# A change to a kernel

A Trainium2 kernel in Tile for eight cores. Each change is traced through the code before it is run; then its result is given, and at the end why.

## The inputs

From the reference program:

~~~python
D_MODEL = 2048
BATCH = 1
SEQ = 256
DEPTH = 1
N_MIXERS = 2
EXPAND = 2
BRANCH_WIDTH = EXPAND * D_MODEL
SC_WIDTH = 3
LRU_CONV_WIDTH = 4
LRU_HEAD_DIM = 256
LRU_HEADS = BRANCH_WIDTH // LRU_HEAD_DIM
RGLRU_C = 8.0
N_CONV_LAYERS = (DEPTH + 1) // N_MIXERS
N_LRU_LAYERS = DEPTH // N_MIXERS
EPS = 1e-6
kernel_name = "hybrid_shortconv_rglru_adaln"
_drawn_inputs = setup_float32
def setup_float32(seed: int = 0) -> dict:
    key = jax.random.key(0)
    ks = jax.random.split(key, 24)
    D, E, H, Dh = D_MODEL, BRANCH_WIDTH, LRU_HEADS, LRU_HEAD_DIM
    nA, nB = N_CONV_LAYERS, N_LRU_LAYERS
    f32 = jnp.float32
    n = lambda k, shape, s: jax.random.normal(k, shape, f32) * s
    x = jax.random.normal(ks[0], (BATCH, SEQ, D), f32)
    c = jax.random.normal(ks[1], (BATCH, D), f32)
    norm_g = 1.0 + n(ks[2], (DEPTH, D), 0.02)
    ada_w = n(ks[3], (DEPTH, D, 3 * D), 0.5 * D ** -0.5)
    ada_b = n(ks[4], (DEPTH, 3 * D), 0.02)
    sc_w_in = n(ks[5], (nA, D, 4 * E), D ** -0.5)
    sc_conv_w = n(ks[6], (nA, SC_WIDTH, E), SC_WIDTH ** -0.5)
    sc_w_out = n(ks[7], (nA, E, D), E ** -0.5)
    lru_w_in = n(ks[8], (nB, D, 2 * E), D ** -0.5)
    lru_conv_w = n(ks[9], (nB, LRU_CONV_WIDTH, E), LRU_CONV_WIDTH ** -0.5)
    lru_conv_b = n(ks[10], (nB, E), 0.02)
    lru_w_a = n(ks[11], (nB, H, Dh, Dh), Dh ** -0.5)
    lru_b_a = n(ks[12], (nB, H, Dh), 0.02)
    lru_w_x = n(ks[13], (nB, H, Dh, Dh), Dh ** -0.5)
    lru_b_x = n(ks[14], (nB, H, Dh), 0.02)
    a_pow_c = jax.random.uniform(ks[15], (nB, E), f32, minval=0.9, maxval=0.999)
    a0 = a_pow_c ** (1.0 / RGLRU_C)
    lru_lambda = jnp.log(a0) - jnp.log1p(-a0)
    lru_w_out = n(ks[16], (nB, E, D), E ** -0.5)
    final_g = 1.0 + n(ks[17], (D,), 0.02)
    return {
        "x": x, "c": c, "norm_g": norm_g, "ada_w": ada_w, "ada_b": ada_b,
        "sc_w_in": sc_w_in, "sc_conv_w": sc_conv_w, "sc_w_out": sc_w_out,
        "lru_w_in": lru_w_in, "lru_conv_w": lru_conv_w, "lru_conv_b": lru_conv_b,
        "lru_w_a": lru_w_a, "lru_b_a": lru_b_a, "lru_w_x": lru_w_x, "lru_b_x": lru_b_x,
        "lru_lambda": lru_lambda, "lru_w_out": lru_w_out, "final_g": final_g,
    }
def setup_float32(seed=0):
    import zlib
    import numpy as np
    out = dict(_drawn_inputs(seed))
    spreads = {}
    factors = {'norm_g': 5.944, 'ada_b': 2.767, 'final_g': 2.829}
    for name, (base, spread) in spreads.items():
        noise = np.random.default_rng([zlib.crc32(name.encode()), seed]).standard_normal(out[name].shape)
        drawn = base * np.exp(spread * noise) if base else spread * noise
        out[name] = __import__('jax').numpy.asarray(drawn.astype(out[name].dtype))
    for name, factor in factors.items():
        out[name] = (out[name] * factor).astype(out[name].dtype)
    return out
def setup_inputs():
    return {k: jnp.asarray(v).astype(jnp.bfloat16) for k, v in setup_float32(0).items()}
~~~

## The kernel

This version passes the check below.

~~~python
import ml_dtypes
import numpy as np
from concourse import bass, mybir
from concourse.libnrt import PhysicalAddress
from concourse.replica_groups import get_dma_mask_from_physical, logical_to_physical_core_id
BF = mybir.dt.bfloat16
F32 = mybir.dt.float32
ALU = mybir.AluOpType
AF = mybir.ActivationFunctionType
GROUPS = [list(range(8))]
D, S, E = 2048, 256, 4096
KT = D // 128
EPS = 1e-6
CHUNKS = [(0, 4), (4, 8), (8, 12), (12, 16)]
ADA_AFTER = [1, 5, 8]
IN_FLIGHT = 1100 << 10
ALL = ("core_a", "core_b", "hbm")
def input_shard_spec():
    return {
        "c": (None, ALL),
        "ada_w": (None, ALL, None),
        "sc_conv_w": (None, None, ALL),
    }
def kernel(tc, ins, outs):
    nc = tc.nc
    out = outs[0]
    V, A, P, T, SP = nc.vector, nc.scalar, nc.gpsimd, nc.tensor, nc.sync
    bf = lambda a: np.asarray(a, dtype=ml_dtypes.bfloat16)
    r = np.arange(32)
    sel2_d = nc.inline_tensor(bf(r[:, None] % 2 == np.arange(2)[None, :]), name="t_sel2")
    with (
        tc.sbuf_pool(name="sb", bufs=1) as sb,
        tc.psum_pool(name="ps", bufs=1) as ps,
        tc.manual_schedule(),
    ):
        def bank(i, shape, dtype=F32, name=None):
            return ps.tile(shape, dtype, name=name or f"bank{i}", tag=f"b{i}")
        c_rows = sb.tile([2, 128], BF, name="c_rows")
        par_rows = sb.tile([60, 128], BF, name="par_rows")
        ident = sb.tile([128, 128], BF, name="ident")
        identf = sb.tile([128, 128], F32, name="identf")
        onesf = sb.tile([128, 128], F32, name="onesf")
        sel2 = sb.tile([32, 2], BF, name="sel2")
        ones_r = sb.tile([16, 128], BF, name="ones_r")
        fg_row = sb.tile([1, D], BF, name="fg_row")
        zeros = sb.tile([128, 512], BF, name="zeros")
        x_in = [sb.tile([128, D], BF, name=f"x_in{t}", tag=f"x_in{t}") for t in range(2)]
        ada_t = [sb.tile([128, 2, 2, (k1 - k0) * 128], BF, name=f"ada{i}", tag=f"ada{i}") for i, (k0, k1) in enumerate(CHUNKS)]
        adag = sb.tile([128, 2, D], BF, name="adag")
        w_t = [[sb.tile([128, 4, 256], BF, name=f"w{h}_{k}") for k in range(KT)] for h in range(2)]
        cv_t = [sb.tile([128, S + 2], F32, name=f"cv{i}") for i in range(2)]
        modall = [sb.tile([32, (k1 - k0) * 128], BF, name=f"modall{i}") for i, (k0, k1) in enumerate(CHUNKS)]
        gall = sb.tile([16, D], BF, name="gall")
        gb_row = sb.tile([1, D], BF, name="gb_row")
        wo_t = [sb.tile([128, 8, 256], BF, name=f"wo{e}") for e in range(4)]
        yall = [sb.tile([128, 8, S], BF, name=f"yall{e}") for e in range(4)]
        ssall = [sb.tile([128, 9], F32, name=f"ssall{t}") for t in range(2)]
        every = [sb.tile([128, 8, 256], BF, name=f"every{t}") for t in range(2)]
        V.memset(zeros[:], 0.0)
        for t in range(2):
            V.memset(ssall[t][:, 8:9], EPS)
        V.memset(onesf[:], 1.0)
        V.memset(ones_r[:], 1.0)
        P.memset(ident[:], 1.0)
        P.affine_select(out=ident[:], in_=ident[:], compare_op=ALU.is_equal, fill=0.0, base=0,
                        pattern=[[-1, 128]], channel_multiplier=1)
        P.affine_select(out=identf[:], in_=onesf[:], compare_op=ALU.is_equal, fill=0.0, base=0,
                        pattern=[[-1, 128]], channel_multiplier=1)
        for i in range(2):
            P.memset(cv_t[i][:, 0:2], 0.0)
        queue = []
        def load(dst, src, limit=True):
            i = SP.dma_start(out=dst, in_=src)
            size = 2 * int(np.prod(dst.shape))
            queue.append((i, size))
            total = 0
            for j in range(len(queue) - 1, -1, -1):
                total += queue[j][1]
                if limit and total > IN_FLIGHT:
                    tc.add_manual_dep(i.ins, queue[j][0].ins.name,
                                      mybir.DependencyInfo(mybir.DependencyClass.Sync, mybir.DependencyReason.DATA),
                                      reason="few loads in flight")
                    break
            return i
        ada = ins["ada_w"][0].rearrange("d (s f) -> d s f", s=3)
        wout = ins["sc_w_out"][0].rearrange("(r e p) d -> p e r d", r=8, e=4)
        win = ins["sc_w_in"][0].rearrange("(k p) (g e) -> p k g e", p=128, g=4)
        def load_ada(i, limit=True):
            k0, k1 = CHUNKS[i]
            for kk in range(2):
                load(ada_t[i][:, kk], ada[kk * 128:(kk + 1) * 128, 0:2, k0 * 128:k1 * 128], limit)
        def load_x(t, c0, c1):
            load(x_in[t][:, c0:c1], ins["x"][0, t * 128:(t + 1) * 128, c0:c1], False)
        A.dma_start(out=c_rows[:], in_=ins["c"][0].rearrange("(k p) -> k p", p=128))
        A.dma_start(out=par_rows[28:60], in_=ins["ada_b"][0, 0:2 * D].rearrange("(k p) -> k p", p=128))
        A.preload_act_table(AF.Silu)
        load_x(0, 0, 1024)
        load_ada(0, False)
        load_x(0, 1024, 2048)
        load_x(1, 0, 1024)
        load_x(1, 1024, 1536)
        load_x(1, 1536, 2048)
        P.dma_start(out=par_rows[0:16], in_=ins["norm_g"][0].rearrange("(k p) -> k p", p=128))
        P.dma_start(out=par_rows[16:28], in_=ins["sc_conv_w"][0].rearrange("t (j p) -> (t j) p", p=128))
        P.dma_start(out=sel2[:], in_=sel2_d[:])
        load(gb_row[:], ins["ada_b"][0:1, 2 * D:3 * D], False)
        load(fg_row[:], ins["final_g"][:].unsqueeze(0), False)
        pid = SP.partition_id()
        def load_w(h, k):
            return load(w_t[h][k][:], win[:, k, :, bass.ds(pid * 512 + h * 256, 256)])
        with tc.collective(
            replica_groups=GROUPS,
            shared_outs=[t[:] for t in (*modall, gall, *yall, *ssall, *every)],
            sems=16,
        ) as cc:
            slots = iter(cc.sems)
            pe_pid = T.partition_id()
            def exchange(dst, src, **how):
                sem = next(slots)
                inc = cc.remote_dma_broadcast_einops(dst, src, remote_sem=sem, **how)
                cc.wait_inc(sem, inc, acquire=[dst])
            warm = bank(0, [128, 512], name="warm")
            def keep_warm(n):
                for _ in range(n):
                    T.matmul(warm[:], lhsT=zeros[:, 0:128], rhs=zeros[:], start=True, stop=True)
            keep_warm(3)
            cT = bank(6, [128, 2], name="cT")
            T.matmul(cT[:], lhsT=c_rows[:], rhs=ident[0:2, 0:2], start=True, stop=True)
            sc = sb.tile([128, 2, 32], BF, name="sc")
            A.activation(out=sc[:], in_=cT[:].unsqueeze(2).to_broadcast([128, 2, 32]), func=AF.Silu)
            A.preload_act_table(AF.Sqrt)
            Gc = sb.tile([128, KT], F32, name="Gc")
            SHc = sb.tile([128, KT], F32, name="SHc")
            parT = sb.tile([128, 60], F32, name="parT")
            ab1 = sb.tile([128, 16], F32, name="ab1")
            def mod_rows(i):
                k0, k1 = CHUNKS[i]
                n = (k1 - k0) * 128
                row = sb.tile([128, n], BF, name=f"modrow{i}", tag="modrow", bufs=2)
                parts = 1 if i else 2
                m = n // parts
                for part in range(parts):
                    pr = bank(6 + part, [128, m], name=f"mrow{i}_{part}")
                    for kk in range(2):
                        for s in range(2):
                            j = kk * 2 + s
                            mm = T.matmul(pr[32 * j:32 * j + 32, :], lhsT=sc[:, kk, :], rhs=ada_t[i][:, kk, s, part * m:(part + 1) * m],
                                          start=True, stop=True)
                    if part:
                        V.tensor_copy(out=row[:, part * m:(part + 1) * m], in_=pr[:])
                    else:
                        A.activation(out=row[:, 0:m], in_=pr[:], func=AF.Copy)
                exchange(modall[i][:], row[0::32, :], repeat="R p f -> S (R p) f")
                return mm
            def load_weights(after):
                w = 0
                for i, before in enumerate(ADA_AFTER + [KT], 1):
                    while w < before:
                        dma = load_w(0, w)
                        if w == 0:
                            tc.add_manual_dep(dma.ins, after.ins.name,
                                              mybir.DependencyInfo(mybir.DependencyClass.Sync, mybir.DependencyReason.DATA),
                                              reason="behind the first exchange")
                        w += 1
                    if i < len(CHUNKS):
                        load_ada(i)
                for k in range(4):
                    load_w(1, k)
                for kk in range(2):
                    for c0 in (0, 1024):
                        load(adag[:, kk, c0:c0 + 1024], ada[kk * 128:(kk + 1) * 128, 2, c0:c0 + 1024])
                for k in range(4, KT):
                    load_w(1, k)
                for e in (3, 0, 1, 2):
                    for rr in (0, 4):
                        load(wo_t[e][:, rr:rr + 4], wout[:, e, rr:rr + 4, bass.ds(pid * 256, 256)])
            mt = {}
            def mod_cols(i, coefs=True):
                k0, k1 = CHUNKS[i]
                mt[i] = bank(7, [128, k1 - k0, 2], name=f"mt{i}")
                for j in range(k1 - k0):
                    T.matmul(mt[i][:, j, :], lhsT=modall[i][:, j * 128:(j + 1) * 128], rhs=sel2[:], start=True, stop=True)
                if coefs:
                    mod_coefs(i)
            def mod_coefs(i):
                k0, k1 = CHUNKS[i]
                V.tensor_tensor(out=Gc[:, k0:k1], in0=mt[i][:, :, 1], in1=ab1[:, k0:k1], op=ALU.add)
                V.tensor_tensor(out=SHc[:, k0:k1], in0=mt[i][:, :, 0], in1=parT[:, 28 + k0:28 + k1], op=ALU.add)
                V.tensor_tensor(out=Gc[:, k0:k1], in0=Gc[:, k0:k1], in1=parT[:, k0:k1], op=ALU.mult)
            ss = sb.tile([128, 2, 9], F32, name="ss")
            V.memset(ss[:], 0.0)
            V.memset(ss[:, :, 8:9], EPS)
            junk = [sb.tile([128, 1024], BF, name=f"junk{i}") for i in range(2)]
            ms = sb.tile([128, 2], F32, name="ms")
            rstd = sb.tile([128, 2], F32, name="rstd")
            xT = [sb.tile([128, 4, S], BF, name=f"xT{i}", tag=f"xT{i}") for i in range(4)]
            px = [bank(2 + i, [128, 4, S], BF, name=f"px{i}") for i in range(4)]
            pieces = {0: 0, 1: 0}
            def squares(eng, t, c0, c1):
                i = pieces[t]
                pieces[t] = i + 1
                x, acc = x_in[t][:, c0:c1], ss[:, t, i:i + 1]
                if eng is A:
                    A.activation(out=junk[0][:, 0:c1 - c0], in_=x, func=AF.Square, scale=D ** -0.5, accum_out=acc)
                else:
                    V.scalar_tensor_tensor(out=junk[1][:, 0:c1 - c0], in0=x, scalar=1.0 / D, in1=x, op0=ALU.mult, op1=ALU.mult, accum_out=acc)
            def cols(t):
                return slice(t * 128, (t + 1) * 128)
            def turn(t, hh):
                for k in range(8 * hh, 8 * hh + 8):
                    T.transpose(px[k // 4][:, k % 4, cols(t)], x_in[t][:, k * 128:(k + 1) * 128], ident[:])
            def take(eng, t, kg):
                if eng is A:
                    A.activation(out=xT[kg][:, :, cols(t)], in_=px[kg][:, :, cols(t)], func=AF.Copy)
                else:
                    V.tensor_copy(out=xT[kg][:, :, cols(t)], in_=px[kg][:, :, cols(t)])
            Rs = sb.tile([128, S], F32, name="Rs")
            def row_scale(t):
                V.tensor_reduce(out=ms[:, t:t + 1], in_=ss[:, t], axis=mybir.AxisListType.X, op=ALU.add)
                V.reciprocal(out=ms[:, t:t + 1], in_=ms[:, t:t + 1])
                A.activation(out=rstd[:, t:t + 1], in_=ms[:, t:t + 1], func=AF.Sqrt)
                T.matmul(R[:, cols(t)], lhsT=rstd[:, t:t + 1].to_broadcast([128, 128]), rhs=identf[:], start=True, stop=True)
            hT = [sb.tile([128, S], BF, name=f"h{k}") for k in range(KT)]
            def norm(kg, j0, j1, scale, c=slice(0, S)):
                V.tensor_tensor(out=xT[kg][:, j0:j1, c], in0=xT[kg][:, j0:j1, c],
                                in1=scale.unsqueeze(1).to_broadcast([128, j1 - j0, c.stop - c.start]), op=ALU.mult)
            def make_h(k, eng=None, c=slice(0, S)):
                src = xT[k // 4][:, k % 4, c]
                if (eng or (A if k % 2 else V)) is V:
                    V.tensor_scalar(out=hT[k][:, c], in0=src, scalar1=Gc[:, k:k + 1], scalar2=SHc[:, k:k + 1], op0=ALU.mult, op1=ALU.add)
                else:
                    A.activation(out=hT[k][:, c], in_=src, func=AF.Identity, scale=Gc[:, k:k + 1], bias=SHc[:, k:k + 1])
            rows = sb.tile([128, 2, 256], F32, name="rows")
            own = bass.ds(pe_pid * 256, 256)
            squares(V, 0, 0, 1024)
            turn(0, 0)
            take(V, 0, 0)
            take(V, 0, 1)
            load_weights(mod_rows(0))
            R = bank(6, [128, S], name="R")
            squares(V, 0, 1024, 1536)
            squares(A, 0, 1536, 2048)
            keep_warm(1)
            turn(0, 1)
            parT_p = bank(7, [128, 60], name="parT_p")
            T.matmul(parT_p[:], lhsT=par_rows[:], rhs=ident[0:60, 0:60], start=True, stop=True)
            V.tensor_copy(out=parT[:], in_=parT_p[:])
            cw_c = parT[:, 16:28]
            V.tensor_scalar(out=ab1[:], in0=parT[:, 44:60], scalar1=1.0, scalar2=None, op0=ALU.add)
            turn(1, 0)
            squares(A, 1, 0, 512)
            row_scale(0)
            squares(V, 1, 512, 1024)
            turn(1, 1)
            mod_cols(0, False)
            squares(V, 1, 1024, 1280)
            squares(A, 1, 1280, 1536)
            squares(V, 1, 1536, 1728)
            squares(A, 1, 1728, 2048)
            keep_warm(1)
            row_scale(1)
            norm(0, 0, 1, R[:, cols(0)], cols(0))
            mod_coefs(0)
            make_h(0, V, cols(0))
            take(A, 1, 0)
            A.activation(out=Rs[:], in_=R[:], func=AF.Copy)
            take(A, 1, 1)
            GB = {0: (0, 0), 3: (0, 1), 1: (1, 0), 2: (1, 1)}
            def proj(acc, h, k, e, first, last, c=slice(0, S)):
                for g in (3, 0, 2, 1):
                    b, half = GB[g]
                    T.matmul(acc[2 * e + b][:, half, c], lhsT=w_t[h][k][:, g, e * 128:(e + 1) * 128], rhs=hT[k][:, c],
                             start=first and c.start == 0 and g in (3, 2), stop=last, skip_group_check=True)
            norm(0, 0, 1, R[:, cols(1)], cols(1))
            make_h(0, V, cols(1))
            accA = [bank(i, [128, 2, S], name=f"accA{i}") for i in range(4)]
            proj(accA, 0, 0, 0, True, False, cols(0))
            norm(0, 1, 2, Rs[:])
            make_h(1, V)
            mod_rows(1)
            for e, t in ((1, 0), (0, 1), (1, 1)):
                proj(accA, 0, 0, e, True, False, cols(t))
            pb = bank(7, [128, 2, 256], name="pb")
            for i, row in enumerate((gb_row, fg_row)):
                T.matmul(pb[:, i, :], lhsT=ones_r[0:1], rhs=row[:, own], start=i == 0, stop=i == 1, skip_group_check=True)
            A.activation(out=rows[:], in_=pb[:], func=AF.Copy)
            norm(0, 2, 4, Rs[:])
            make_h(2)
            make_h(3)
            for kg in (2, 3):
                for t in range(2):
                    take(V, t, kg)
            norm(1, 0, 4, Rs[:])
            yT = [sb.tile([128, S], BF, name=f"y{e}") for e in range(4)]
            def gating(acc, e, j):
                pq, pr = acc[2 * e], acc[2 * e + 1]
                cv = cv_t[j % 2]
                vv = sb.tile([128, S], F32, name=f"vv{j}", tag="vv", bufs=2)
                sg = sb.tile([128, S], F32, name=f"sg{j}", tag="sg", bufs=2)
                u = sb.tile([128, S], F32, name=f"u{j}", tag="u", bufs=2)
                tt = sb.tile([128, S], F32, name=f"tt{j}", tag="tt", bufs=2)
                A.activation(out=vv[:], in_=pr[:, 1, :], func=AF.Copy)
                V.tensor_tensor(out=cv[:, 2:], in0=pr[:, 0, :], in1=vv[:], op=ALU.mult)
                A.activation(out=sg[:], in_=pq[:, 1, :], func=AF.Silu)
                yield
                A.activation(out=u[:], in_=cv[:, 2:], func=AF.Copy, scale=cw_c[:, 8 + j:9 + j])
                V.tensor_tensor(out=tt[:], in0=pq[:, 0, :], in1=sg[:], op=ALU.mult)
                V.scalar_tensor_tensor(out=u[:], in0=cv[:, 1:S + 1], scalar=cw_c[:, 4 + j:5 + j], in1=u[:], op0=ALU.mult, op1=ALU.add)
                V.scalar_tensor_tensor(out=u[:], in0=cv[:, 0:S], scalar=cw_c[:, j:j + 1], in1=u[:], op0=ALU.mult, op1=ALU.add)
                yield
                V.tensor_tensor(out=yT[j][:], in0=u[:], in1=tt[:], op=ALU.mult)
                exchange(yall[j][:], yT[j][:], repeat="R p s -> S p R s")
            rows_at = {3: 2, 7: 3}
            cols_at = {2: 1, 6: 2, 10: 3}
            hs_at = {2: (4, 5, 6, 7), 6: (8, 9, 10, 11), 10: (12, 13, 14, 15)}
            for k in range(KT):
                for e in (1, 0) if k else ():
                    proj(accA, 0, k, e, False, k == KT - 1)
                if k in cols_at:
                    mod_cols(cols_at[k])
                    for kh in hs_at[k]:
                        make_h(kh)
                if k in rows_at:
                    mod_rows(rows_at[k])
                if k == 3:
                    norm(2, 0, 4, Rs[:])
                if k == 5:
                    norm(3, 0, 4, Rs[:])
                    A.preload_act_table(AF.Silu)
            for j in range(2):
                for _ in gating(accA, j, j):
                    pass
            v_pid = V.partition_id()
            accB = [bank(4 + i, [128, 2, S], name=f"accB{i}") for i in range(4)]
            grow = sb.tile([128, 1024], BF, name="grow")
            gate = sb.tile([128, 256], BF, name="gate")
            BOTH = 12
            for k in range(BOTH):
                for e in range(2):
                    proj(accB, 1, k, e, k == 0, False)
                if k == 5:
                    for h in range(2):
                        pr = bank(h, [128, 512], name=f"grow_p{h}")
                        for kk in range(2):
                            for b in range(2):
                                j = kk * 2 + b
                                T.matmul(pr[32 * j:32 * j + 32, :], lhsT=sc[:, kk, :], rhs=adag[:, kk, b * 1024 + h * 512:b * 1024 + h * 512 + 512], start=True, stop=True)
                        A.activation(out=grow[:, h * 512:h * 512 + 512], in_=pr[:], func=AF.Copy)
                    for b in range(2):
                        exchange(gall[0:16, b * 1024:(b + 1) * 1024], grow[32 * b::64], repeat="R p f -> S (R p) f")
                if k == 10:
                    pg = bank(2, [128, 256], name="pg")
                    T.matmul(pg[:], lhsT=ones_r[:], rhs=gall[:, own], start=True, stop=True)
                    V.tensor_tensor(out=gate[:], in0=pg[:], in1=rows[:, 0, :], op=ALU.add)
            for k in range(BOTH, KT):
                proj(accB, 1, k, 0, False, k == KT - 1)
            g2 = gating(accB, 0, 2)
            next(g2)
            next(g2)
            for k in range(BOTH, KT):
                proj(accB, 1, k, 1, False, k == KT - 1)
            g3 = gating(accB, 1, 3)
            next(g3)
            for g in (g2, g3):
                for _ in g:
                    pass
            A.preload_act_table(AF.Sqrt)
            for r in (0, 4):
                V.tensor_tensor(out=wo_t[3][:, r:r + 4], in0=wo_t[3][:, r:r + 4],
                                in1=gate[:].unsqueeze(1).to_broadcast([128, 4, 256]), op=ALU.mult)
            po = [bank(t, [128, 256], name=f"po{t}") for t in range(2)]
            pu = [bank(2 + t, [128, 256], name=f"pu{t}") for t in range(2)]
            def outp(e, t):
                for r in range(8):
                    first, last = (e == 0 and r == 0, e == 2 and r == 7) if e < 3 else (r == 0, False)
                    T.matmul((pu if e < 3 else po)[t][:], lhsT=yall[e][:, r, t * 128:(t + 1) * 128], rhs=wo_t[e][:, r, :],
                             start=first, stop=last)
            def join(t):
                tmp = sb.tile([128, 256], F32, name=f"tmp{t}", tag="tmp", bufs=1)
                res = sb.tile([128, 256], BF, name=f"res{t}")
                V.tensor_tensor(out=tmp[:], in0=pu[t][:], in1=gate[:], op=ALU.mult)
                V.tensor_tensor(out=res[:], in0=tmp[:], in1=x_in[t][:, bass.ds(v_pid * 256, 256)], op=ALU.add)
                return res
            def finish(t, res):
                outp(3, t)
                T.matmul(po[t][:], lhsT=ident[:], rhs=res[:], start=False, stop=True)
            zg = [sb.tile([128, 256], BF, name=f"zg{t}") for t in range(2)]
            st = [sb.tile([128, 4], F32, name=f"st{t}") for t in range(2)]
            fin = [sb.tile([128, 8, 256], BF, name=f"fin{t}") for t in range(2)]
            def scaled(t):
                zz = sb.tile([128, 256], BF, name=f"zz{t}", tag="zz", bufs=1)
                V.tensor_tensor(out=zg[t][:], in0=po[t][:], in1=rows[:, 1, :], op=ALU.mult)
                A.activation(out=zz[:], in_=po[t][:], func=AF.Square, scale=D ** -0.5, accum_out=st[t][:, 0:1])
            def sums(t):
                exchange(ssall[t][:, 0:8], st[t][:, 0:1], repeat="R p f -> S p (R f)")
            def rms(t):
                V.tensor_reduce(out=st[t][:, 1:2], in_=ssall[t][:], axis=mybir.AxisListType.X, op=ALU.add)
                V.reciprocal(out=st[t][:, 2:3], in_=st[t][:, 1:2])
                A.activation(out=st[t][:, 3:4], in_=st[t][:, 2:3], func=AF.Sqrt)
            def to_rank0(t, arrived):
                for arm in tc.SwitchCoreId([mybir.EngineType.Pool]):
                    rank, phys, masks = chip(arm)
                    to = PhysicalAddress.from_phys(phys[0], node_id=arm.node_id_4)
                    if rank:
                        cc.remote_dma(every[t][:, rank, :], zg[t][:], remote_sem=arrived, pid=to.pnc, local_sem=sent[t],
                                      routing_id=to.rid, dma_engine_mask=masks[rank])
            def chip(arm):
                rank = arm.logical % 8
                phys = [logical_to_physical_core_id(arm.logical - rank + r, arm.node_id_4) for r in range(8)]
                return rank, phys, [get_dma_mask_from_physical(p, phys[0]) for p in phys]
            def store(t, arrived):
                dest = out[0, t * 128:(t + 1) * 128, :].rearrange("p (r n) -> p r n", r=8)
                for arm in tc.SwitchCoreId([mybir.EngineType.Pool, mybir.EngineType.SP, mybir.EngineType.DVE,
                                            mybir.EngineType.Activation]):
                    rank, phys, masks = chip(arm)
                    if rank:
                        cc.wait_inc(sent[t], bin(masks[rank]).count("1"), acquire_for_writing=[zg[t][:]], block_collective=True)
                    else:
                        cc.wait_inc(arrived, sum(bin(m).count("1") for m in masks[1:]), acquire=[every[t][:]])
                        for r0, r1 in ((0, 1), (1, 3), (3, 6)):
                            V.tensor_scalar(out=fin[t][:, r0:r1, :], in0=every[t][:, r0:r1, :] if r0 else zg[t][:].unsqueeze(1),
                                            scalar1=st[t][:, 3:4], scalar2=None, op0=ALU.mult)
                        A.activation(out=fin[t][:, 6:8, :], in_=every[t][:, 6:8, :], func=AF.Copy, scale=st[t][:, 3:4])
                        for r0, r1 in ((0, 3), (3, 6), (6, 8)):
                            SP.dma_start(out=dest[:, r0:r1, :], in_=fin[t][:, r0:r1, :])
            arrived = [next(slots) for t in range(2)]
            sent = [next(slots) for t in range(2)]
            for e in range(3):
                for t in range(2):
                    outp(e, t)
            res = [join(t) for t in range(2)]
            for t in range(2):
                finish(t, res[t])
                scaled(t)
                to_rank0(t, arrived[t])
                if t:
                    rms(0)
                sums(t)
            store(0, arrived[0])
            rms(1)
            store(1, arrived[1])
~~~

## The check

Each version is built for the chip and then run in the instruction-level simulator with its race detector on. The run must end, and the outputs must be finite and agree with the reference within bounds. A version can fail by a data race, a semaphore race, a deadlock, NaN or inf, wrong values, a read of memory that it has not written, or a refusal by the build. The simulator fills memory that was never written with NaN and refuses most reads of bytes that still belong to an earlier tile. Tile gives a tile its slot at its first write; tiles of one tag take their slots in the order in which the code first writes them, while other ready work may be reordered; a deadlock over slots is found when the kernel is built.

## Change 1, to the kernel above

~~~diff
--- before.py
+++ after.py
@@ -115,10 +115,11 @@
         ) as cc:
             slots = iter(cc.sems)
             pe_pid = T.partition_id()
-            def exchange(dst, src, **how):
+            def exchange(dst, src, later=False, **how):
                 sem = next(slots)
                 inc = cc.remote_dma_broadcast_einops(dst, src, remote_sem=sem, **how)
-                cc.wait_inc(sem, inc, acquire=[dst])
+                wait = lambda: cc.wait_inc(sem, inc, acquire=[dst])
+                return wait if later else wait()
             warm = bank(0, [128, 512], name="warm")
             def keep_warm(n):
                 for _ in range(n):
@@ -146,12 +147,13 @@
                             j = kk * 2 + s
                             mm = T.matmul(pr[32 * j:32 * j + 32, :], lhsT=sc[:, kk, :], rhs=ada_t[i][:, kk, s, part * m:(part + 1) * m],
                                           start=True, stop=True)
+                    first = mm if part == 0 else first
                     if part:
                         V.tensor_copy(out=row[:, part * m:(part + 1) * m], in_=pr[:])
                     else:
                         A.activation(out=row[:, 0:m], in_=pr[:], func=AF.Copy)
                 exchange(modall[i][:], row[0::32, :], repeat="R p f -> S (R p) f")
-                return mm
+                return first
             def load_weights(after):
                 w = 0
                 for i, before in enumerate(ADA_AFTER + [KT], 1):
@@ -240,6 +242,7 @@
             R = bank(6, [128, S], name="R")
             squares(V, 0, 1024, 1536)
             squares(A, 0, 1536, 2048)
+            squares(V, 1, 512, 1024)
             keep_warm(1)
             turn(0, 1)
             parT_p = bank(7, [128, 60], name="parT_p")
@@ -249,17 +252,17 @@
             V.tensor_scalar(out=ab1[:], in0=parT[:, 44:60], scalar1=1.0, scalar2=None, op0=ALU.add)
             turn(1, 0)
             squares(A, 1, 0, 512)
+            squares(A, 1, 1024, 1280)
             row_scale(0)
-            squares(V, 1, 512, 1024)
             turn(1, 1)
             mod_cols(0, False)
-            squares(V, 1, 1024, 1280)
-            squares(A, 1, 1280, 1536)
-            squares(V, 1, 1536, 1728)
-            squares(A, 1, 1728, 2048)
+            squares(V, 1, 1280, 1536)
+            squares(V, 1, 1536, 1792)
+            squares(A, 1, 1792, 2048)
             keep_warm(1)
+            norm(0, 0, 1, R[:, cols(0)], cols(0))
             row_scale(1)
-            norm(0, 0, 1, R[:, cols(0)], cols(0))
+            keep_warm(1)
             mod_coefs(0)
             make_h(0, V, cols(0))
             take(A, 1, 0)
@@ -392,7 +395,7 @@
                 V.tensor_tensor(out=zg[t][:], in0=po[t][:], in1=rows[:, 1, :], op=ALU.mult)
                 A.activation(out=zz[:], in_=po[t][:], func=AF.Square, scale=D ** -0.5, accum_out=st[t][:, 0:1])
             def sums(t):
-                exchange(ssall[t][:, 0:8], st[t][:, 0:1], repeat="R p f -> S p (R f)")
+                return exchange(ssall[t][:, 0:8], st[t][:, 0:1], later=True, repeat="R p f -> S p (R f)")
             def rms(t):
                 V.tensor_reduce(out=st[t][:, 1:2], in_=ssall[t][:], axis=mybir.AxisListType.X, op=ALU.add)
                 V.reciprocal(out=st[t][:, 2:3], in_=st[t][:, 1:2])
@@ -408,21 +411,24 @@
                 rank = arm.logical % 8
                 phys = [logical_to_physical_core_id(arm.logical - rank + r, arm.node_id_4) for r in range(8)]
                 return rank, phys, [get_dma_mask_from_physical(p, phys[0]) for p in phys]
-            def store(t, arrived):
+            def scale(t, r0, r1):
                 dest = out[0, t * 128:(t + 1) * 128, :].rearrange("p (r n) -> p r n", r=8)
+                for q0, q1 in ((0, 1), (1, r1)) if r0 == 0 else ((r0, r1),):
+                    src = every[t][:, q0:q1, :] if q0 else zg[t][:].unsqueeze(1)
+                    if q0 < 6:
+                        V.tensor_scalar(out=fin[t][:, q0:q1, :], in0=src, scalar1=st[t][:, 3:4], scalar2=None, op0=ALU.mult)
+                    else:
+                        A.activation(out=fin[t][:, q0:q1, :], in_=src, func=AF.Copy, scale=st[t][:, 3:4])
+                SP.dma_start(out=dest[:, r0:r1, :], in_=fin[t][:, r0:r1, :])
+            def rank0_arms():
                 for arm in tc.SwitchCoreId([mybir.EngineType.Pool, mybir.EngineType.SP, mybir.EngineType.DVE,
                                             mybir.EngineType.Activation]):
-                    rank, phys, masks = chip(arm)
-                    if rank:
-                        cc.wait_inc(sent[t], bin(masks[rank]).count("1"), acquire_for_writing=[zg[t][:]], block_collective=True)
-                    else:
-                        cc.wait_inc(arrived, sum(bin(m).count("1") for m in masks[1:]), acquire=[every[t][:]])
-                        for r0, r1 in ((0, 1), (1, 3), (3, 6)):
-                            V.tensor_scalar(out=fin[t][:, r0:r1, :], in0=every[t][:, r0:r1, :] if r0 else zg[t][:].unsqueeze(1),
-                                            scalar1=st[t][:, 3:4], scalar2=None, op0=ALU.mult)
-                        A.activation(out=fin[t][:, 6:8, :], in_=every[t][:, 6:8, :], func=AF.Copy, scale=st[t][:, 3:4])
-                        for r0, r1 in ((0, 3), (3, 6), (6, 8)):
-                            SP.dma_start(out=dest[:, r0:r1, :], in_=fin[t][:, r0:r1, :])
+                    yield chip(arm)
+            def wait_columns(t, rank, masks):
+                if rank:
+                    cc.wait_inc(sent[t], bin(masks[rank]).count("1"), acquire_for_writing=[zg[t][:]], block_collective=True)
+                else:
+                    cc.wait_inc(arrived[t], sum(bin(m).count("1") for m in masks[1:]), acquire=[every[t][:]])
             arrived = [next(slots) for t in range(2)]
             sent = [next(slots) for t in range(2)]
             for e in range(3):
@@ -435,7 +441,20 @@
                 to_rank0(t, arrived[t])
                 if t:
                     rms(0)
-                sums(t)
-            store(0, arrived[0])
+                got = sums(t)
+                if t == 0:
+                    got()
+            for rank, phys, masks in rank0_arms():
+                wait_columns(0, rank, masks)
+                if rank == 0:
+                    scale(0, 0, 3)
+                    scale(0, 6, 8)
+            got()
             rms(1)
-            store(1, arrived[1])
+            for rank, phys, masks in rank0_arms():
+                if rank == 0:
+                    scale(0, 3, 6)
+                wait_columns(1, rank, masks)
+                if rank == 0:
+                    for r0, r1 in ((0, 3), (3, 6), (6, 8)):
+                        scale(1, r0, r1)
~~~

### Trace

1. The hunks in order.
   - `exchange` gains `later`, which returns the wait as a closure instead of emitting it.
   - `mod_rows` returns part 0's last matmul. That moves the edge in front of the first `load_w`.
   - In the head, squares of `x_in[1]` move and are recut. This touches `ss[:,1,i]` and `junk`.
   - `norm(0,0,1,R[:, cols(0)],...)` moves ahead of `row_scale(1)` (bank 6, `xT[0]`), and one `keep_warm(1)` is added (bank 0).
   - `sums` passes `later=True`.
   - `store` splits into `scale`, `rank0_arms` and `wait_columns`.
   - In the tail loop, `got()` for t=1 falls between two core switches, and block 0's columns 3:6 are scaled in the second switch.

2. Python names. In `mod_rows`, `first = mm if part == 0 else first` binds at part 0 and keeps that value at part 1. With `parts = 1` only part 0 runs. `arrived` and `sent` are read inside `wait_columns`, which is called after both lists exist. The new function `scale` collides with no variable: `norm` has its own parameter of that name, and elsewhere it is a keyword. All names resolve.

3. Earlier weight load. `load_w(0, 0)` now waits for bank 6's last matmul of `mod_rows(0)`. Could SP wait on something queued behind itself? That matmul needs `sc` (from `c_rows`, an Activation DMA) and `ada_t[0]`, whose loads use `limit=False` and sit earlier on SP. The load's destination `w_t[0][0]` is fresh memory. No cycle exists, and no data relied on the later edge.

4. Squares coverage. For t=0 the pieces are 0:1024, 1024:1536 and 1536:2048, indices 0 to 2. For t=1 the issue order is V 512:1024 (index 0), A 0:512 (1), A 1024:1280 (2), V 1280:1536 (3), V 1536:1792 (4), A 1792:2048 (5). Together they cover 0:2048 once: 512+512+256+256+256+256 = 2048. Indices stay below 8, so the EPS column is untouched. Unused columns 6 and 7 hold 0 from `V.memset(ss[:], 0.0)`, which comes before every call. The widest `junk` use is 1024, which fits.

5. Could the moved squares block a queue? V's 512:1024 now stands before the `parT` copy and waits for `load_x(1, 0, 1024)`. A's 1024:1280 stands before `row_scale(0)`'s square root and waits for `load_x(1, 1024, 1536)`. Both loads are issued unlimited on SP before any weight load, and none waits on Vector, Scalar or TensorE results. The squares run late at worst.

6. Bank 6, R. The new order is R matmul for `cols(0)`, Vector `norm` reading `R[:, cols(0)]`, `row_scale(1)`, then R matmul for `cols(1)` with `start=True`. Two questions arise.
   - Can the second matmul collide with the Vector read? The Trainium skill's PSUM page says a TensorE write and a Vector read in one bank and quadrant at once raise a collision. Tile serialises same-bank pairs of two engines within a tensor, and R is one tile, so the matmul waits for the norm. In addition, `row_scale(1)`'s reduce follows the norm on Vector and feeds the `rstd` the matmul loads.
   - Does the second start destroy columns 0:128? The same page says only bits are cleared, not data. `Rs[:]` copied from R therefore still gets both halves.
   
   A circular wait would need the norm to depend on `row_scale(1)`. It needs only `take(V, 0, 0)`'s `xT[0]` and the first R matmul.

7. In-place norm. `norm` multiplies `xT[0][:, 0:1, 0:128]` by R. Later `make_h(0, V, cols(0))` reads it after `mod_coefs(0)`. `take(A, 1, 0)` writes columns 128:256 only, and `norm(0, 0, 1, R[:, cols(1)], cols(1))` scales that half once. No element is scaled twice.

8. The extra `keep_warm(1)` writes `warm`, bank 0, after `row_scale(1)` on TensorE. `accA[0]`, also tag `b0`, is first written later in the code by `proj`. `warm` has no later use, so the slot passes on normally.

9. Semaphore slots: four `modall`, four `yall`, two `gall`, two `ssall`, two `arrived`, two `sent`, which is 16 of `sems=16`. `later` takes its slot at the call, so the order is unchanged on all cores. Each wait closure captures its own `sem` and `inc` in its own frame. No semaphore serves two streams.

10. Tail loop by hand. At t=0: `finish`, `scaled`, `to_rank0(0)`, `sums(0)`, then `got()` at once. At t=1: `finish`, `scaled`, `to_rank0(1)`, `rms(0)`, `sums(1)` with no wait. `rms(0)` reads `ssall[0]` after its acquire. After the loop `got` is t=1's closure. The first switch runs, then `got()`, then `rms(1)`. Is `ssall[1]` read before its acquire? Its only reader is `rms(1)`, which stands after `got()`. Its EPS column 8 was set at the start, and the exchange fills 0:8.

11. Cross-core hang. Rank 0 waits for `arrived[0]` before `got()`, while other ranks wait for `sent[0]` before `got()`. Every core issues `to_rank0(0)`, `to_rank0(1)` and `sums(1)` before entering the first switch, and none of these sends depends on a peer's later wait. Thus `arrived[0]`, the sent count and `ssall[1]`'s count can all complete. `block_collective=True` was already present on the `sent` waits.

12. Columns at rank 0. The first switch runs `scale(0,0,3)`: Vector pieces (0,1) from `zg[0]` and (1,3) from `every[0]`, then a store of 0:3. `scale(0,6,8)` runs on Activation and stores 6:8. The second switch runs `scale(0,3,6)` on Vector and stores 3:6. Block 1 is then waited for and `(0,3),(3,6),(6,8)` run. All eight columns of both blocks are written once, and `fin` slices are disjoint.

13. Is the second switch's read of `every[0][:, 3:6]` ordered after the arrival wait, which lies in the first? The wait acquires all of `every[0][:]` in the first switch's rank 0 arm. Tile schedules a conditional block as a unit and derives the semaphores from tracked accesses, and Vector itself already consumed `every[0][:, 1:3]` after that wait. So Vector's own queue has passed the wait. `st[0][:, 3:4]` comes from `rms(0)` before both switches, and `rms(1)` writes `st[1]` only. Nothing rewrites `zg[0]` or `every[0]`.

14. Engines in the arms are Pool, SP, Vector and Activation, and the list names exactly those. Operands match the previous store: `tensor_scalar` and `activation` from SBUF to SBUF.

15. Weighing: no fault emerged. The riskiest new access is `scale(0, 3, 6)` in the second switch, closed by `acquire=[every[t][:]]` in the earlier arm plus Vector's prior consumption behind it. Next is the deferred `got()`, closed by its place before `rms(1)`. The forecast is a pass, with slight doubt about how waits carry across the switch arms.

Verdict before the run: it passes the check (chance of passing: 88 in 100).

### Result

The version passed the check.

## Why change 1 passed

A near version deadlocked:

~~~text
concourse.bass_interp.DeadlockException: Deadlock detected!
Tile accA0_386 (needed by I-390, InstMatmult from kernel.py::274) is waiting for a slot of tag 'b0' of pool 'ps' (bufs=1); all of that tag's slots are held by warm_202.
If the tiles on a line above must be live at the same time, raise bufs= for their tag or give some of them another tag.
Core 0, ins I-391, InstMatmult from kernel.py::274 deadlocked waiting for instruction I-390, InstMatmult from kernel.py::274 to start in instruction I-391
Core 0, ins I-392, InstMatmult from kernel.py::274 deadlocked waiting for instruction I-391, InstMatmult from kernel.py::274 to start in instruction I-392
[cut]
~~~

From that version to this one:

~~~diff
--- before.py
+++ after.py
@@ -263,4 +263,5 @@
             norm(0, 0, 1, R[:, cols(0)], cols(0))
             row_scale(1)
+            keep_warm(1)
             mod_coefs(0)
             make_h(0, V, cols(0))
@@ -280,5 +281,4 @@
             norm(0, 1, 2, Rs[:])
             make_h(1, V)
-            keep_warm(1)
             mod_rows(1)
             for e, t in ((1, 0), (0, 1), (1, 1)):
~~~

The place most easily broken is bank 0. `warm` and `accA[0]` share tag `b0` of pool `ps`, and `bufs=1` gives them one slot. `warm` keeps it until its last matmul. `proj(accA, 0, 0, 0, True, False, cols(0))` first writes `accA[0]`, because `GB[3]` is `(0, 1)`. Every `keep_warm` must therefore stand before that call. Here the last one follows `row_scale(1)`, ahead of the `accA` allocation, and no later line writes `warm`.

The near version has a `keep_warm(1)` after `make_h(1, V)`, behind that `proj`. The message names both sides: `accA0_386`, needed by matmul I-390, waits for a slot of `b0` held by `warm_202`. `warm` cannot be released until its last matmul has run, and that matmul comes later in code order under `tc.manual_schedule()`. I-391 and I-392 only queue behind I-390. The two hunks move this one line. The rule comes from the message and the code. The near version failed while building, so nothing of it reaches a chip.

In the tail, `scale(0, 3, 6)` reads `every[0]` after the first switch has joined. A reader after the join waits for the largest count announced in any arm, so `arrived[0]` covers it.

The trace in hindsight. The forecast was right, and its reason holds. Step 8 decided the point that broke the near version: `warm` has no later use than the added `keep_warm(1)`, which stands before the first write of `accA[0]`.

Step 11 is false in two phrases. "Every core issues `to_rank0(0)`": `if rank:` leaves seven senders. "Rank 0 waits for `arrived[0]` before `got()`": `cc.wait_inc` there only declares the count, and the reads of `every[0]` wait. Its conclusion of no hang stands.

The 16 slots of step 9 and the 2048 columns of step 4 recount correctly. The pass and the join rule settle step 15's doubt about waits across switch arms. No step rested on left-out lines.

To carry over. Under `tc.manual_schedule()`, when a filler matmul into a bank whose tag has `bufs=1` is added or moved, check that the filler tile's last write stands before the first write of the next tile of that tag.
